# A change to a kernel

A Trainium2 kernel in Tile. Each change is traced through the code before it is run; then its result is given, and at the end why.

## The inputs

From the reference program:

~~~python
D_MODEL = 1024
BATCH = 1
SEQ = 256
DEPTH = 4
CHUNK = 64
Q_BLOCK = 128
N_MIXERS = 3
MLA_HEADS = 16
QK_NOPE = 64
QK_ROPE = 32
V_HEAD = 64
Q_LORA = 384
KV_LORA = 256
ROPE_THETA = 10000.0
CONV_WIDTH = 31
POOL_WINDOWS = (2, 4, 8, 16)
POOL_GROUPS = len(POOL_WINDOWS)
D_FF = 4 * D_MODEL
NORM_EPS = 1e-6
NEG_INF = -1e30
kernel_name = "hybrid_mla_conformer_pool_trunk"
_first_inputs = setup_inputs
_narrow_inputs = setup_inputs
~~~

The reference program's inputs, by name, type and shape:

~~~text
x: float32 [1, 256, 1024]
c: float32 [1, 1024]
positions: int32 [1, 256]
ada_w: float32 [4, 1024, 6144]
ada_b: float32 [4, 6144]
norm_g: float32 [4, 4, 1024]
mla_w_dq: float32 [2, 1024, 384]
mla_q_norm_g: float32 [2, 384]
mla_w_uq: float32 [2, 384, 1536]
mla_w_dkv: float32 [2, 1024, 288]
mla_kv_norm_g: float32 [2, 256]
mla_w_ukv: float32 [2, 256, 2048]
mla_w_o: float32 [2, 1024, 1024]
conv_w_pw1: float32 [1, 1024, 2048]
conv_b_pw1: float32 [1, 2048]
conv_w_dw: float32 [1, 31, 1024]
conv_b_dw: float32 [1, 1024]
conv_ln_g: float32 [1, 1024]
conv_ln_b: float32 [1, 1024]
conv_w_pw2: float32 [1, 1024, 1024]
conv_b_pw2: float32 [1, 1024]
pool_w: float32 [1, 4, 256, 256]
pool_b: float32 [1, 4, 256]
pool_scale: float32 [1, 1024]
ffn_w1: float32 [4, 1024, 4096]
ffn_w2: float32 [4, 4096, 1024]
~~~

## The kernel

This version passes the check below.

~~~python
import math
from contextlib import ExitStack
import numpy as np
import concourse.bass as bass
import concourse.tile as tile
from concourse import mybir
from concourse.masks import make_identity
from concourse._compat import with_exitstack
F32 = mybir.dt.float32
F32R = mybir.dt.float32r
I32 = mybir.dt.int32
BF16 = mybir.dt.bfloat16
AF = mybir.ActivationFunctionType
ALU = mybir.AluOpType
AX = mybir.AxisListType
PSUM = bass.MemoryType.PSUM
P = 128
D = 1024
S = 256
NT = S // P
KT = D // P
DEPTH = 4
HEADS = 16
NOPE = 64
ROPE = 32
VH = 64
QL = 384
KVL = 256
QKD = NOPE + ROPE
CHUNK = 64
CW = 31
EPS = 1e-6
NEG = -1e30
HG = 4
NG = HEADS // HG
NFC = 16
SCALE = 1.0 / math.sqrt(QKD)
NRAW = 5
NADA = 4
NHL = 6
GFREE = 2
CF = 15
@with_exitstack
def tile_trunk(ctx: ExitStack, tc: tile.TileContext, x, cT, pos, invf, ada_w, ada_bg,
               w_dkv, w_dq, q_g, kv_g, w_ukv, w_uq, w_o,
               w_pw1, b_pw1, w_dw, b_dw, ln_g, ln_b, w_pw2, b_pw2,
               pool_w, pool_b, pool_s, pool_band, w1, w2, out, nsub=2 * DEPTH):
    nc = tc.nc
    V = nc.vector
    A = nc.scalar
    G = nc.gpsimd
    T = nc.tensor
    cp = ctx.enter_context(tc.tile_pool(name="cp", bufs=1))
    raws = ctx.enter_context(tc.tile_pool(name="raws", bufs=NRAW))
    araws = ctx.enter_context(tc.tile_pool(name="araws", bufs=NADA))
    his = ctx.enter_context(tc.tile_pool(name="his", bufs=NHL))
    los = ctx.enter_context(tc.tile_pool(name="los", bufs=NHL))
    act = ctx.enter_context(tc.tile_pool(name="act", bufs=1))
    tmp = ctx.enter_context(tc.tile_pool(name="tmp", bufs=2))
    sm = ctx.enter_context(tc.tile_pool(name="sm", bufs=4))
    ps = ctx.enter_context(tc.tile_pool(name="ps", bufs=1, space=PSUM))
    dr = ctx.enter_context(tc.tile_pool(name="dr", bufs=3, space=bass.MemoryType.DRAM))
    def bank(tag, name):
        return ps.tile([P, 512], F32, tag=tag, name=name, bufs={"y": 4, "h": 3, "ada": 1}[tag])
    ctx.enter_context(tc.manual_schedule(engines={mybir.EngineType.SP}))
    ct_in = cp.tile([P, KT], F32, name="ct_in")
    nc.sync.dma_start(ct_in, cT)
    xs = cp.tile([P, NT, D], F32, name="xs")
    pos_sb = cp.tile([P, NT], I32, name="pos_sb")
    bg = cp.tile([P, 2, 512], F32, name="bg")
    G.memset(bg, 0.0)
    ident = cp.tile([P, P], F32, name="ident")
    make_identity(nc, ident)
    mhalf = cp.tile([P, 1], F32, name="mhalf")
    G.memset(mhalf, -0.5)
    ones_c = cp.tile([P, 32], F32, name="ones_c")
    G.memset(ones_c, 1.0)
    ones_f = cp.tile([33, P], F32, name="ones_f")
    G.memset(ones_f, 1.0)
    ones_r = cp.tile([1, P], F32R, name="ones_r")
    V.tensor_copy(ones_r, ones_f[0:1])
    c_act = cp.tile([P, KT, 32], F32, name="c_act")
    A.activation(c_act, ct_in.unsqueeze(2).to_broadcast([P, KT, 32]), AF.Silu)
    def rsqrt_eps(*ms):
        v = sm.tile([P, 1], F32, tag="v", name="v")
        if len(ms) == 3:
            e = sm.tile([P, 1], F32, tag="v", name="e")
            G.tensor_scalar(e, ms[0], ms[1], None, ALU.add)
            ms = (e, ms[2])
        if len(ms) == 1:
            G.tensor_scalar(v, ms[0], EPS, None, ALU.add)
        else:
            G.tensor_scalar(v, ms[0], ms[1], EPS, ALU.add, ALU.add)
        r = sm.tile([P, 1], F32, tag="r", name="r")
        gate["pow"] = G.tensor_tensor(r, v, mhalf, op=ALU.pow)
        return r
    def sq(src, n, acc):
        junk = tmp.tile([P, 512], BF16, tag="junk", name="junk", bufs=1)
        A.activation(junk[:, :src.shape[-1]], src, AF.Square, scale=1.0 / math.sqrt(n),
                     accum_out=acc)
    gate = {"act": None, "dve": None, "pool": None, "pe": None, "free": 0}
    def nosync(ins, behind):
        tc.add_manual_dep(ins.ins, behind.ins.name,
                          mybir.DependencyInfo(mybir.DependencyClass.NoSync,
                                               mybir.DependencyReason.DATA),
                          reason="after the chain")
    def after(ins, eng):
        if gate[eng] is not None and -12 < gate["free"] <= 0:
            nosync(ins, gate[eng])
    fetched = {}
    def fetch(src):
        raw = raws.tile([P, D], F32, tag="raw", name="raw")[0:src.shape[0], 0:src.shape[1]]
        nc.sync.dma_start(raw, src)
        fetched[(src.tensor.name, src.offset)] = raw
    def load(src, pre=None):
        o = (slice(0, src.shape[0]), slice(0, src.shape[1]))
        key = (src.tensor.name, src.offset)
        if key not in fetched:
            fetch(src)
        raw = fetched.pop(key)
        if pre is not None:
            pre(raw)
        h = his.tile([P, D], F32R, tag="hi", name="hi")[o]
        l = los.tile([P, D], F32R, tag="lo", name="lo")[o]
        after(A.copy(h, raw), "act")
        after(V.tensor_tensor(l, raw, h.bitcast(F32), op=ALU.subtract), "dve")
        gate["free"] -= 1
        return h, l
    rows = {}
    todo = [(i, g, k) for i in range(DEPTH) for g in (0, 2, 1) for k in range(KT)][KT:]
    nfetched = [0]
    units = []
    scope = [None]
    grp = {}
    def ada_fetch(n):
        for _ in range(n):
            if nfetched[0] == len(todo):
                return
            i, g, k = todo[nfetched[0]]
            nfetched[0] += 1
            raw = araws.tile([P, 2048], F32, tag="araw", name="araw")
            nc.sync.dma_start(raw, ada_w[i, g, k])
            units.append((i, g, k, raw))
            if k == 5:
                nc.sync.dma_start(bg[0:P:32], ada_bg[i, g])
    def ada(n, vec=False):
        for _ in range(n):
            if not units:
                ada_fetch(1)
            if not units:
                return
            i, g, k, raw = units.pop(0)
            if k == 0:
                grp.clear()
            if vec:
                ck = c_act[:, k, 0:1]
                first = "acc" not in grp
                if first:
                    grp["acc"] = scope[0].tile([P, 2048], F32, tag="acc", name="acc", bufs=1)
                acc = grp["acc"]
                for h in range(2):
                    sl = slice(D * h, D * h + D)
                    if first:
                        V.tensor_scalar(acc[:, sl], raw[:, sl], ck, None, ALU.mult)
                    else:
                        V.scalar_tensor_tensor(acc[:, sl], raw[:, sl], ck, acc[:, sl],
                                               op0=ALU.mult, op1=ALU.add)
            else:
                ada_mm(c_act[:, k, :], raw, k == KT - 1 and "acc" not in grp)
            if k == KT - 1:
                if "acc" in grp:
                    ada_mm(ones_c, grp["acc"], True)
                row = act.tile([P, 512], F32, tag=f"row{g}", name=f"row{g}",
                               bufs=2 if g == 1 else 1)
                V.tensor_tensor(row, grp["pt"], bg[:, 0], op=ALU.add)
                if g == 1:
                    V.tensor_tensor(row, row, bg[:, 1], op=ALU.mult)
                else:
                    V.scalar_tensor_tensor(row[64:], row[64:], 1.0, bg[64:, 1],
                                           op0=ALU.add, op1=ALU.mult)
                rows[(i, g)] = row
    def ada_mm(lhsT, raw, stop):
        first = "pt" not in grp
        if first:
            grp["pt"] = bank("ada", "adap")
        for j in range(4):
            mm = T.matmul(grp["pt"][32 * j:32 * j + 32, :], lhsT, raw[:, 512 * j:512 * j + 512],
                          start=first, stop=stop)
            if gate["pe"] is not None:
                nosync(mm, gate["pe"])
    def first_fetch(h):
        raw = []
        for q in range(4):
            raw.append(araws.tile([P, 2048], F32, tag="araw", name="araw"))
            nc.sync.dma_start(raw[q], ada_w[0, 0, 4 * h + q])
        return raw
    def first_sums(h, raw):
        pt = bank("ada" if h == 0 else "h", "adaf")
        for q in range(4):
            for kk in range(2):
                for j in range(2):
                    c0 = 1024 * kk + 512 * j
                    p0 = 64 * j + 32 * h
                    T.matmul(pt[p0:p0 + 32, :], c_act[:, 2 * q + kk, :], raw[q][:, c0:c0 + 512],
                             start=(q == 0 and kk == 0), stop=(q == 3 and kk == 1))
        return pt
    def first_rows(h, pt):
        row = rows[(0, 0)]
        s = slice(64 + 32 * h, 96 + 32 * h)
        V.tensor_tensor(row[s], pt[s], bg[s, 0], op=ALU.add)
        a = V.scalar_tensor_tensor(row[s], row[s], 1.0, bg[s, 1], op0=ALU.add, op1=ALU.mult)
        G.partition_broadcast(bct["a"][:, 512 * h:512 * h + 512], row[s.start:s.start + 1, :],
                              channels=P)
        s = slice(32 * h, 32 * h + 32)
        nosync(V.tensor_tensor(row[s], pt[s], bg[s, 0], op=ALU.add), a)
    bct = {}
    def bcast(tag, row, j):
        t = act.tile([P, D], F32, tag=f"bc_{tag}", name=f"bc_{tag}")
        for h in range(2):
            p0 = 32 * (2 * j + h)
            ins = G.partition_broadcast(t[:, 512 * h:512 * h + 512], row[p0:p0 + 1, :], channels=P)
            if tag == "g" and gate["pool"] is not None:
                nosync(ins, gate["pool"])
        bct[tag] = t
    def prep(row):
        bcast("a", row, 1)
        bct["sh"] = row
    def pieces(t):
        return [slice(0, 512), slice(512, 1024)] if t == 0 else \
            [slice(0, 512), slice(512, 768), slice(768, 1024)]
    def cols(ms):
        return [ms[:, n:n + 1] for n in range(ms.shape[-1])]
    def scaled(t):
        xa = tmp.tile([P, D], F32, tag="xa", name="xa")
        pcs = pieces(t)
        ms = sm.tile([P, 3], F32, tag="ms", name="ms")[:, 0:len(pcs)]
        for n, sl in enumerate(pcs):
            sq(xs[:, t, sl], D, ms[:, n:n + 1])
        for h in range(2):
            sl = slice(512 * h, 512 * h + 512)
            V.tensor_tensor(xa[:, sl], xs[:, t, sl], bct["a"][:, sl], op=ALU.mult)
        return xa, ms
    def shifts(h, tag):
        b = bank(tag, "hT_ps")
        for k in range(4):
            T.matmul(b[:, k * P:(k + 1) * P], bct["sh"][32 * h:32 * h + 1, k * P:(k + 1) * P],
                     ones_f[32 * h:32 * h + 1, :], start=(k == 0), stop=False,
                     skip_group_check=True)
        return b
    def prenorm_tok(t, xa, ms):
        r = rsqrt_eps(*cols(ms))
        dg = tmp.tile([P, P], F32, tag="dg", name="dg")
        A.activation(dg, ident, AF.Copy, scale=r)
        bs = []
        for h in range(2):
            b = shifts(h, "y" if t and h else "h")
            for k in range(4):
                kk = 4 * h + k
                mm = T.matmul(b[:, k * P:(k + 1) * P], xa[:, kk * P:(kk + 1) * P], dg,
                              start=False, stop=True, skip_group_check=True)
                if t:
                    gate["pe"] = mm
            bs.append(b.rearrange("p (k t) -> p k t", k=4))
        return bs
    def split_sink():
        hi = act.tile([P, KT, S], F32R, tag="hT_hi", name="hT_hi")
        lo = act.tile([P, KT, S], F32R, tag="hT_lo", name="hT_lo")
        def fill(t, h, b):
            for k0, nk in ((0, 2), (2, 2)) if t and not h else ((0, 4),):
                o = (slice(None), slice(4 * h + k0, 4 * h + k0 + nk), slice(t * P, (t + 1) * P))
                bk = b[:, k0:k0 + nk]
                gate["act"] = A.copy(hi[o], bk)
                gate["dve"] = V.tensor_tensor(lo[o], bk, hi[o].bitcast(F32), op=ALU.subtract)
            gate["free"] = GFREE
        class Sink:
            prepare = staticmethod(scaled)
            bs = {}
            def chain(self, t, xa, ms):
                self.bs[t] = prenorm_tok(t, xa, ms)
            def finish(self, t):
                for h, b in enumerate(self.bs.pop(t)):
                    fill(t, h, b)
        Sink.fill = staticmethod(fill)
        return Sink(), hi, lo
    def start(sink):
        rows[(0, 0)] = bct["sh"] = act.tile([P, 512], F32, tag="row0", name="row0")
        bct["a"] = act.tile([P, D], F32, tag="bc_a", name="bc_a")
        xas, dgs = [], []
        def sums(t):
            ms = sm.tile([P, 3], F32, tag="ms", name="ms")[:, 0:2]
            for n in range(2):
                sq(xs[:, t, 512 * n:512 * n + 512], D, ms[:, n:n + 1])
            r = rsqrt_eps(*cols(ms))
            dg = tmp.tile([P, P], F32, tag="dg", name="dg")
            A.activation(dg, ident, AF.Copy, scale=r)
            dgs.append(dg)
            xas.append(tmp.tile([P, D], F32, tag="xa", name="xa"))
        def channels(h, pt):
            first_rows(h, pt)
            sl = slice(512 * h, 512 * h + 512)
            for t in range(NT):
                xa = V.tensor_tensor(xas[t][:, sl], xs[:, t, sl], bct["a"][:, sl], op=ALU.mult)
            for t in range(NT):
                b = shifts(h, "h")
                for k in range(4):
                    kk = 4 * h + k
                    gate["pe"] = T.matmul(b[:, k * P:(k + 1) * P], xas[t][:, kk * P:(kk + 1) * P],
                                          dgs[t], start=False, stop=True, skip_group_check=True)
                sink.fill(t, h, b.rearrange("p (k t) -> p k t", k=4))
            return xa
        def down_weights(a, b):
            for src, w in ((w_dkv, KVL + ROPE), (w_dq, QL)):
                for k in range(a, b, 2):
                    fetch(src[0].rearrange("p k n -> p (k n)")[:, w * k:w * (k + 2)])
        nc.sync.dma_start(xs[:, 0], x[0])
        nc.sync.dma_start(bg[0:P:32], ada_bg[0, 0])
        rope_tables()
        sums(0)
        raw = first_fetch(0)
        nc.sync.dma_start(xs[:, 1], x[1])
        down_weights(0, 4)
        sums(1)
        pt = first_sums(0, raw)
        raw = first_fetch(1)
        down_weights(4, 8)
        xa = channels(0, pt)
        channels(1, first_sums(1, raw))
        gate.update(act=None, dve=xa, free=0)
    def small_loads():
        nc.sync.dma_start(qgs, q_g.rearrange("j p k -> p j k"))
        nc.sync.dma_start(kgs, kv_g.rearrange("j p k -> p j k"))
        for nm, src in (("b1", b_pw1), ("bd", b_dw), ("lg", ln_g), ("lb", ln_b)):
            nc.sync.dma_start(vecs[nm], src[0])
        nc.sync.dma_start(wd, w_dw[0])
    def postnorm(t, ys, last=False):
        pcs = pieces(t)
        ms = sm.tile([P, 3], F32, tag="ms", name="msy")[:, 0:len(pcs)]
        vs = []
        for n, sl in enumerate(pcs):
            h = sl.start // 512
            hs = slice(sl.start - 512 * h, sl.stop - 512 * h)
            if hs.start == 0:
                v = tmp.tile([P, 512], F32, tag="v", name="v", bufs=3)
            sq(ys[h][:, hs], D, ms[:, n:n + 1])
            V.tensor_tensor(v[:, hs], ys[h][:, hs], bct["g"][:, sl], op=ALU.mult)
            vs.append(v[:, hs])
        r = rsqrt_eps(*cols(ms))
        for sl, v in zip(pcs, vs):
            V.scalar_tensor_tensor(xs[:, t, sl], v, r, xs[:, t, sl], op0=ALU.mult, op1=ALU.add)
            if last:
                nc.sync.dma_start(out[t, :, sl], xs[:, t, sl])
    def boundary(ys, sink, units):
        ada(units)
        for t in range(NT):
            if ys is not None:
                postnorm(t, ys[t], last=sink is None)
            if sink is not None:
                p = sink.prepare(t)
                if t == 1:
                    sink.finish(0)
                sink.chain(t, *p)
        if sink is not None:
            sink.finish(1)
            gate["pool"] = gate["pow"]
    def mm3(o, ah, al, bh, bl, start, stop):
        T.matmul(o, ah, bh, start=start, stop=False, skip_group_check=True)
        T.matmul(o, ah, bl, start=False, stop=False, skip_group_check=True)
        return T.matmul(o, al, bh, start=False, stop=stop, skip_group_check=True)
    def colblock(src, hh, hl, name):
        parts = [load(src[p]) for p in range(2)]
        b = bank("h", name)
        for p, (wh, wl) in enumerate(parts):
            for k in range(4):
                kk = 4 * p + k
                for f in range(2):
                    s = slice(k * 256 + f * P, k * 256 + f * P + P)
                    mm3(b[:, 256 * f:256 * f + 256], wh[:, s], wl[:, s], hh[:, kk], hl[:, kk],
                        start=(kk == 0 and f == 0), stop=(kk == KT - 1))
        return b
    def rowblock(srcs, lh, ll, y, first, last):
        parts = [load(s_) for s_ in srcs]
        ks = range(len(parts))
        if last:
            order = [(k, t, ns) for t in range(NT) for ns in pieces(t) for k in ks]
        else:
            order = [(k, t, ns) for k in ks for t in range(NT) for ns in pieces(0)]
        for k, t, ns in order:
            wh, wl = parts[k]
            ts = slice(t * P, (t + 1) * P)
            n = ns.start // 512
            mm = mm3(y[t][n][:, ns.start - 512 * n:ns.stop - 512 * n], lh[k][:, ts], ll[k][:, ts],
                     wh[:, ns], wl[:, ns], start=(first and k == 0), stop=(last and k == ks[-1]))
            if last:
                gate["pe"] = mm
    def y_banks():
        return [[bank("y", f"y{t}{n}") for n in range(2)] for t in range(NT)]
    def ffn(i, h, units, ahead, mid):
        hh, hl = h
        bcast("g", rows[(i, 1)], 1)
        y = None
        with tc.tile_pool(name=f"ffn{i}", bufs=3) as fp:
            scope[0] = fp
            pend = []
            for c in range(NFC):
                hb = colblock(w1[i, c], hh, hl, "h1")
                r = fp.tile([P, 512], F32, tag="r", name="r", bufs=2)
                A.activation(r, hb, AF.Relu)
                gh = fp.tile([P, 512], F32R, tag="gh", name="gh")
                A.activation(gh, r, AF.Square)
                V.tensor_tensor(r, r, r, op=ALU.mult)
                gl = fp.tile([P, 512], F32R, tag="gl", name="gl")
                gli = V.tensor_tensor(gl, r, gh.bitcast(F32), op=ALU.subtract)
                with tc.issue_after(gli.ins):
                    ada(units[c], vec=True)
                if c == CF:
                    ada_fetch(ahead)
                if c == 12:
                    mid()
                pend.append((c, gh, gl))
                if len(pend) == 2 and c < NFC - 1:
                    if y is None:
                        y = y_banks()
                    cc, gh, gl = pend.pop(0)
                    rowblock([w2[i, 2 * cc + k] for k in range(2)], halves(gh), halves(gl), y,
                             cc == 0, False)
            rowblock([w2[i, 2 * cc + k] for cc in (NFC - 2, NFC - 1) for k in range(2)],
                     halves(pend[0][1]) + halves(pend[1][1]),
                     halves(pend[0][2]) + halves(pend[1][2]), y, False, True)
        return y
    def halves(g):
        return [g[:, 0:S], g[:, S:]]
    cs = cp.tile([P, NT, 2, 16], F32, name="cs")
    sn = cp.tile([P, NT, 2, 16], F32, name="sn")
    def rope_tables():
        nc.sync.dma_start(pos_sb, pos)
        fr = cp.tile([P, 16], F32, name="fr")
        nc.sync.dma_start(fr, invf.to_broadcast([P, 16]))
        pf = sm.tile([P, NT], F32, tag="pf", name="pf")
        V.tensor_copy(pf, pos_sb)
        ang = sm.tile([P, NT, 16], F32, tag="ang", name="ang")
        for t in range(NT):
            V.tensor_scalar(ang[:, t], fr, pf[:, t:t + 1], None, ALU.mult)
        magic = 1.5 * 2.0 ** 23
        kq = sm.tile([P, NT, 16], F32, tag="kq", name="kq")
        for mult in (2.0 ** 12, 1.0):
            full = 2.0 * math.pi * mult
            V.tensor_scalar(kq, ang, 1.0 / full, magic, ALU.mult, ALU.add)
            V.tensor_scalar(kq, kq, magic, None, ALU.subtract)
            rest = full
            for s in range(5):
                if s < 4:
                    q = 2.0 ** (math.floor(math.log2(rest)) - 6)
                    part = math.floor(rest / q) * q
                else:
                    part = rest
                rest -= part
                V.scalar_tensor_tensor(ang, kq, -part, ang, op0=ALU.mult, op1=ALU.add)
        lim = 3.1415925
        V.tensor_scalar(ang, ang, lim, -lim, ALU.min, ALU.max)
        A.activation(sn[:, :, 0], ang, AF.Sin)
        V.tensor_scalar(sn[:, :, 1], sn[:, :, 0], -1.0, None, ALU.mult)
        V.scalar_tensor_tensor(ang, ang, -1.0, ang, op0=ALU.mult, op1=ALU.max)
        V.tensor_scalar(ang, ang, -1.0, math.pi / 2, ALU.mult, ALU.add)
        A.activation(cs[:, :, 0], ang, AF.Sin)
        V.tensor_copy(cs[:, :, 1], cs[:, :, 0])
    def rope(t, src, dst, nh):
        def bc(tab):
            return tab[:, t].unsqueeze(1).to_broadcast([P, nh, 2, 16])
        X = src.rearrange("p h (a f) -> p h a f", a=2)
        a = sm.tile([P, nh, 2, 16], F32, tag=f"ra{nh}", name="ra", bufs=2)
        b = sm.tile([P, nh, 2, 16], F32, tag=f"rb{nh}", name="rb", bufs=2)
        V.tensor_tensor(a, X, bc(cs), op=ALU.mult)
        V.tensor_tensor(b, X, bc(sn), op=ALU.mult)
        V.tensor_tensor(dst[:, :, 0:16], a[:, :, 0], b[:, :, 1], op=ALU.add)
        V.tensor_tensor(dst[:, :, 16:32], a[:, :, 1], b[:, :, 0], op=ALU.add)
    def mla(i, h, units, ahead):
        j = i // 3
        hh, hl = h
        with tc.tile_pool(name=f"mla{i}", bufs=1) as mp:
            qg, kg = qgs[:, j], kgs[:, j]
            qf = [mp.tile([P, NT, HG, QKD + 2], F32, name=f"qf{k}") for k in range(1)]
            kf = [mp.tile([P, NT, HG, QKD + 2], F32, name=f"kf{k}") for k in range(1)]
            for k in range(1):
                G.memset(qf[k][:, :, :, QKD:], 0.0)
                G.memset(kf[k][:, :, :, QKD:], 0.0)
                for t in range(NT):
                    G.memset(qf[k][0:CHUNK, t, :, QKD + t:QKD + t + 1], NEG)
                    G.memset(kf[k][CHUNK:, t, :, QKD + t:QKD + t + 1], 1.0)
            kr = mp.tile([P, NT, 1, ROPE], F32, name="kr")
            def down(src, width, rank, gains, nm):
                hi = mp.tile([P, rank // P, S], F32R, name=f"{nm}_hi")
                lo = mp.tile([P, rank // P, S], F32R, name=f"{nm}_lo")
                bs = [bank("y", f"{nm}{t}") for t in range(NT)]
                for kk in range(KT):
                    if kk % 2 == 0:
                        wh, wl = load(src[:, width * kk:width * (kk + 2)])
                    ws = slice((kk % 2) * width, (kk % 2 + 1) * width)
                    for t in range(NT):
                        ts = slice(t * P, (t + 1) * P)
                        mm3(bs[t][:, :width], hh[:, kk, ts], hl[:, kk, ts],
                            wh[:, ws], wl[:, ws], start=(kk == 0), stop=(kk == KT - 1))
                    if kk == 3:
                        yield None
                for t in range(NT):
                    ms = sm.tile([P, 3], F32, tag="ms", name="msc")
                    sq(bs[t][:, :rank], rank, ms[:, 0:1])
                    r = rsqrt_eps(ms[:, 0:1])
                    cn = tmp.tile([P, D], F32, tag="xa", name="cn")
                    V.tensor_scalar(cn[:, :rank], bs[t][:, :rank], r, None, ALU.mult)
                    if width > rank:
                        rope(t, bs[t][:, rank:width].unsqueeze(1), kr[:, t], 1)
                    b = bank("h", f"{nm}T")
                    for k in range(rank // P):
                        T.transpose(b[:, k * P:(k + 1) * P], cn[:, k * P:(k + 1) * P], ident)
                    for k in range(rank // P):
                        o = (slice(None), k, slice(t * P, (t + 1) * P))
                        bk = b[:, k * P:(k + 1) * P]
                        A.activation(hi[o], bk, AF.Copy, scale=gains[:, k:k + 1])
                        V.scalar_tensor_tensor(lo[o], bk, gains[:, k:k + 1], hi[o].bitcast(F32),
                                               op0=ALU.mult, op1=ALU.subtract)
                yield hi, lo
            dkv = down(w_dkv[j].rearrange("p k n -> p (k n)"), KVL + ROPE, KVL, kg, "ck")
            dq = down(w_dq[j].rearrange("p k n -> p (k n)"), QL, QL, qg, "cq")
            next(dkv)
            next(dq)
            ckh, ckl = next(dkv)
            cqh, cql = next(dq)
            def up_weights(g):
                for src in (w_ukv[j, g], w_uq[j, g][:, :2 * QL], w_uq[j, g][:, 2 * QL:]):
                    fetch(src)
            up_weights(0)
            ada(units[0])
            oh = act.tile([P, KT, S], F32R, tag="hT_hi", name="o_hi")
            ol = act.tile([P, KT, S], F32R, tag="hT_lo", name="o_lo")
            def project(g):
                q_, k_ = qf[0], kf[0]
                if g == 1:
                    ada(units[1])
                v_ = mp.tile([P, NT, HG, VH], F32, tag="v", name="v_sb", bufs=2)
                wh, wl = load(w_ukv[j, g])
                for t in range(NT):
                    b = bank("h", "kv_ps")
                    ts = slice(t * P, (t + 1) * P)
                    for k in range(2):
                        ws = slice(512 * k, 512 * k + 512)
                        mm3(b, ckh[:, k, ts], ckl[:, k, ts], wh[:, ws], wl[:, ws],
                            start=(k == 0), stop=(k == 1))
                    bb = b.rearrange("p (h d) -> p h d", h=HG)
                    A.copy(k_[:, t, :, 0:NOPE], bb[:, :, 0:NOPE])
                    V.tensor_copy(v_[:, t], bb[:, :, NOPE:])
                    G.tensor_copy(k_[:, t, :, NOPE:QKD], kr[:, t].to_broadcast([P, HG, ROPE]))
                wq = [load(w_uq[j, g][:, :2 * QL]), load(w_uq[j, g][:, 2 * QL:])]
                if g + 1 < NG:
                    up_weights(g + 1)
                for t in range(NT):
                    b = bank("h", "q_ps")
                    ts = slice(t * P, (t + 1) * P)
                    for k in range(3):
                        wh, wl = wq[k // 2]
                        ws = slice(QL * (k % 2), QL * (k % 2) + QL)
                        mm3(b[:, :QL], cqh[:, k, ts], cql[:, k, ts], wh[:, ws], wl[:, ws],
                            start=(k == 0), stop=(k == 2))
                    bb = b[:, :QL].rearrange("p (h d) -> p h d", h=HG)
                    A.copy(q_[:, t, :, 0:NOPE], bb[:, :, 0:NOPE])
                    rope(t, bb[:, :, NOPE:], q_[:, t, :, NOPE:QKD], HG)
                kT = mp.tile([P, HG, S], F32, tag="kT", name="kT", bufs=1)
                qT = mp.tile([P, HG, S], F32, tag="qT", name="qT", bufs=1)
                n = QKD + 2
                for s_, d_, cpy in ((k_, kT, A.copy), (q_, qT, V.tensor_copy)):
                    for h2 in range(2):
                        b = bank("h", "qkT_ps")
                        for e in range(2):
                            for t in range(NT):
                                c0 = e * S + t * P
                                T.transpose(b[0:n, c0:c0 + P], s_[:, t, 2 * h2 + e, :], ident)
                        cpy(d_[0:n, 2 * h2:2 * h2 + 2, :],
                            b[0:n, :].rearrange("p (e t) -> p e t", e=2))
                return kT, qT, v_
            def scores(g, kT, qT, v_, tag="y"):
                n = QKD + 2
                p0 = mp.tile([P, HG, P], F32, tag="p0", name="p0")
                p1 = mp.tile([P, HG, S], F32, tag="p1", name="p1")
                mx = sm.tile([P, NT, HG], F32, tag="mx", name="mx")
                nm = sm.tile([P, NT, HG], F32, tag="nm", name="nm")
                su = sm.tile([P, NT, HG], F32, tag="su", name="su")
                rc = sm.tile([P, NT, HG], F32, tag="rc", name="rc")
                for t, hs in ((0, (0, 1, 2, 3)), (1, (0, 1)), (1, (2, 3))):
                    b = bank(tag, "s_ps")
                    w = P * (t + 1)
                    pr = p0 if t == 0 else p1
                    for e, h in enumerate(hs):
                        T.matmul(b[:, e * w:(e + 1) * w], qT[0:n, h, t * P:(t + 1) * P],
                                 kT[0:n, h, 0:w], start=(e == 0), stop=True,
                                 skip_group_check=True)
                    hsl = slice(hs[0], hs[-1] + 1)
                    V.tensor_reduce(mx[:, t, hsl], b.rearrange("p (e k) -> p e k", k=w),
                                    axis=AX.X, op=ALU.max)
                    V.tensor_scalar(nm[:, t, hsl], mx[:, t, hsl], -SCALE, None, ALU.mult)
                    for e, h in enumerate(hs):
                        A.activation(pr[:, h, :], b[:, e * w:(e + 1) * w], AF.Exp, scale=SCALE,
                                     bias=nm[:, t, h:h + 1], accum_out=su[:, t, h:h + 1])
                    V.reciprocal(rc[:, t, hsl], su[:, t, hsl])
                    for h in hs:
                        V.tensor_scalar(pr[:, h, :], pr[:, h, :], rc[:, t, h:h + 1], None, ALU.mult)
                return g, p0, p1, v_
            def values(g, p0, p1, v_, tag="y"):
                ptA = mp.tile([P, HG, S], F32, tag="ptA", name="ptA")
                ptB = mp.tile([P, HG, P], F32, tag="p0", name="ptB")
                for src, c0, dst, cpy in ((p0, 0, ptA[:, :, 0:P], A.copy),
                                          (p1, 0, ptA[:, :, P:], V.tensor_copy),
                                          (p1, P, ptB, A.copy)):
                    b = bank(tag, "pT_ps")
                    for h in range(HG):
                        T.transpose(b[:, h * P:(h + 1) * P], src[:, h, c0:c0 + P], ident)
                    cpy(dst, b.rearrange("p (h t) -> p h t", h=HG))
                b = bank(tag, "o_ps")
                for pr in range(2):
                    for e in range(2):
                        h = 2 * pr + e
                        T.matmul(b[64 * e:64 * e + 64, pr * S:pr * S + S], v_[:, 0, h, :],
                                 ptA[:, h, :], start=(pr == 0), stop=False, skip_group_check=True)
                    for e in range(2):
                        h = 2 * pr + e
                        T.matmul(b[64 * e:64 * e + 64, pr * S + P:pr * S + S], v_[:, 1, h, :],
                                 ptB[:, h, :], start=False, stop=True, skip_group_check=True)
                o = (slice(None), slice(2 * g, 2 * g + 2), slice(None))
                bb = b.rearrange("p (a t) -> p a t", a=2)
                A.copy(oh[o], bb)
                V.tensor_tensor(ol[o], bb, oh[o].bitcast(F32), op=ALU.subtract)
            def out_rows(g):
                rowblock([w_o[j, 2 * g + k] for k in range(2)],
                         [oh[:, 2 * g + k] for k in range(2)],
                         [ol[:, 2 * g + k] for k in range(2)], y, g == 0, False)
            cur = project(0)
            for g in range(NG - 1):
                sc = scores(g, *cur)
                cur = project(g + 1)
                values(*sc)
                ada(units[2 + g])
            y = y_banks()
            sc = scores(NG - 1, *cur, tag="h")
            values(*sc, tag="h")
            ada(units[5])
            if (i, 2) in rows:
                prep(rows[(i, 2)])
            bcast("g", rows[(i, 1)], 0)
            out_rows(0)
            out_rows(1)
            ada_fetch(ahead)
            rowblock([w_o[j, 4 + k] for k in range(4)], [oh[:, 4 + k] for k in range(4)],
                     [ol[:, 4 + k] for k in range(4)], y, False, True)
        return y
    def conv(i, h, units, ahead):
        j = i // 3
        hh, hl = h
        with tc.tile_pool(name=f"conv{i}", bufs=1) as vp:
            scope[0] = vp
            i32 = vp.tile([P, 32], F32, name="i32")
            V.tensor_tensor(i32, ident[:, 0:32], ident[:, 32:64], op=ALU.add)
            V.tensor_tensor(i32, i32, ident[:, 64:96], op=ALU.add)
            V.tensor_tensor(i32, i32, ident[:, 96:128], op=ALU.add)
            up = [vp.tile([P, 288], F32, name=f"up{k}") for k in range(3)]
            for k in range(3):
                G.memset(up[k][:, 0:30], 0.0)
                G.memset(up[k][:, 286:288], 0.0)
            ctok = [[bank("y", f"ctok{t}{n}") for n in range(2)] for t in range(NT)]
            def taps(m, u4, dg, c0, w):
                b = bank("h", "dw_ps")
                for mm in range(8):
                    for q in range(4):
                        T.matmul(b[32 * q:32 * q + 32, 0:w], dg[:, mm, q, :],
                                 u4[:, q, mm + c0:mm + c0 + w], start=(mm == 0), stop=(mm == 7))
                uc = vp.tile([P, S], F32, tag="uc", name="uc", bufs=2)
                A.activation(uc[:, 0:w], b[:, 0:w], AF.Identity, bias=vecs["bd"][:, m:m + 1])
                for t in range(w // P):
                    T.transpose(ctok[c0 // P + t][m // 4][:, (m % 4) * P:(m % 4) * P + P],
                                uc[:, t * P:(t + 1) * P], ident)
            def diags(m):
                dg = vp.tile([P, 8, 4, 32], F32, tag="dg", name="dg", bufs=2)
                V.tensor_tensor(dg, wd[:, m].rearrange("p (a b) -> p a b", a=8).unsqueeze(3)
                                .to_broadcast([P, 8, 4, 32]),
                                i32.unsqueeze(1).unsqueeze(1).to_broadcast([P, 8, 4, 32]),
                                op=ALU.mult)
                return dg
            def spread_taps(m, ud):
                u4 = vp.tile([P, 4, 264], F32, tag="u4", name="u4", bufs=3)
                for jj in range(4):
                    nc.sync.dma_start(u4[32 * jj:32 * jj + 32],
                                      ud[:, :, 8 * jj:8 * jj + 264].rearrange("b r t -> r b t"))
                return m, u4
            pend, dgs, uds = [], [], []
            for m in range(2):
                for p in range(2):
                    fetch(w_pw1[j, m, p])
            for m in range(KT):
                if m + 2 < KT:
                    for p in range(2):
                        fetch(w_pw1[j, m + 2, p])
                hb = colblock(w_pw1[j, m], hh, hl, "pw1")
                sg = vp.tile([P, S], F32, tag="sg", name="sg", bufs=2)
                A.activation(sg, hb[:, S:], AF.Sigmoid, bias=vecs["b1"][:, 8 + m:9 + m])
                u = up[m % 3]
                V.scalar_tensor_tensor(u[:, 30:286], hb[:, :S], vecs["b1"][:, m:m + 1], sg,
                                       op0=ALU.add, op1=ALU.mult)
                ud = dr.tile([4, 32, 288], F32, tag="ud", name="ud")
                nc.sync.dma_start(ud.rearrange("b r t -> (b r) t"), u)
                uds.append((m, ud))
                if m > 0:
                    pend.append(spread_taps(*uds.pop(0)))
                if m > 0:
                    dgs.append(diags(m - 1))
                if len(pend) == 2:
                    taps(*pend.pop(0), dgs.pop(0), 0, S)
                ada(units[m], vec=True)
            pend.append(spread_taps(*uds.pop(0)))
            dgs.append(diags(KT - 1))
            for t in range(NT):
                for p, dg in zip(pend, dgs):
                    taps(*p, dg, t * P, P)
            prep(rows[(i, 2)])
            bcast("g", rows[(i, 1)], 0)
            sh_ = act.tile([P, KT, S], F32R, tag="hT_hi", name="s_hi")
            sl_ = act.tile([P, KT, S], F32R, tag="hT_lo", name="s_lo")
            un = []
            for t in range(NT):
                st = sm.tile([P, 2, 6], F32, tag="st", name="st")
                for n in range(2):
                    V.bn_stats(st[:, n], ctok[t][n])
                mv = sm.tile([P, 2], F32, tag="mv", name="mv")
                V.bn_aggr(mv, st)
                r = rsqrt_eps(mv[:, 1:2])
                xn = tmp.tile([P, D], F32, tag="xa", name="un")
                for n in range(2):
                    V.tensor_scalar(xn[:, 512 * n:512 * n + 512], ctok[t][n], mv[:, 0:1], r,
                                    ALU.subtract, ALU.mult)
                un.append(xn)
            ada(units[8])
            y = y_banks()
            b2h, b2l = load(b_pw2[j])
            for t in range(NT):
                for n in range(2):
                    ns = slice(512 * n, 512 * n + 512)
                    T.matmul(y[t][n], ones_r, b2h[:, ns], start=True, stop=False, skip_group_check=True)
                    T.matmul(y[t][n], ones_r, b2l[:, ns], start=False, stop=False, skip_group_check=True)
            for g in range(4):
                b = bank("h", "sT_ps")
                for k in range(2):
                    for t in range(NT):
                        kk = 2 * g + k
                        T.transpose(b[:, k * S + t * P:k * S + t * P + P],
                                    un[t][:, kk * P:(kk + 1) * P], ident)
                sv = vp.tile([P, 4, 264], F32, tag="u4", name="sv", bufs=3)
                sv = sv.rearrange("p a b -> p (a b)")[:, 0:2 * S].rearrange("p (a b) -> p a b", a=2)
                for k in range(2):
                    kk = 2 * g + k
                    A.activation(sv[:, k], b[:, k * S:(k + 1) * S], AF.Silu,
                                 scale=vecs["lg"][:, kk:kk + 1], bias=vecs["lb"][:, kk:kk + 1])
                o = (slice(None), slice(2 * g, 2 * g + 2), slice(None))
                V.tensor_copy(sh_[o], sv)
                V.tensor_tensor(sl_[o], sv, sh_[o].bitcast(F32), op=ALU.subtract)
            for g in range(2):
                rowblock([w_pw2[j, 2 * g + k] for k in range(2)],
                         [sh_[:, 2 * g + k] for k in range(2)],
                         [sl_[:, 2 * g + k] for k in range(2)], y, False, False)
            ada_fetch(ahead)
            rowblock([w_pw2[j, 4 + k] for k in range(4)], [sh_[:, 4 + k] for k in range(4)],
                     [sl_[:, 4 + k] for k in range(4)], y, False, True)
        return y
    def pool_consts(pp, j):
        psc = pp.tile([P, D], F32, name="psc")
        nc.sync.dma_start(psc, pool_s[j].to_broadcast([P, D]))
        band = pp.tile([P, 4, NT, P + 16], F32, name="band")
        nc.sync.dma_start(band, pool_band)
        shb = pp.tile([P, D], F32, name="shb")
        for h in range(2):
            G.partition_broadcast(shb[:, 512 * h:512 * h + 512],
                                  bct["sh"][32 * h:32 * h + 1, :], channels=P)
        return psc, band, shb
    def pool(i, head, consts, units, ahead):
        j = i // 3
        psc, band, shb = consts
        if True:
            def gains(raw):
                r = raw.rearrange("p (g k d) -> p g k d", g=2, k=2)
                for g in range(2):
                    sl = 512 * gains.n + 256 * g
                    V.tensor_tensor(r[:, g], r[:, g],
                                    psc[:, sl:sl + 256].unsqueeze(1).to_broadcast([P, 2, 256]),
                                    op=ALU.mult)
                gains.n += 1
            gains.n = 0
            def gain_row(raw):
                V.tensor_tensor(raw, raw, psc[0:1, :], op=ALU.mult)
            for k in range(2):
                fetch(pool_w[j, k])
            fetch(pool_b[j])
            hs = []
            class Sink:
                prepare = staticmethod(scaled)
                def chain(self, t, xa, ms):
                    r = rsqrt_eps(*cols(ms))
                    for h in range(2):
                        sl = slice(512 * h, 512 * h + 512)
                        V.scalar_tensor_tensor(xa[:, sl], xa[:, sl], r, shb[:, sl],
                                               op0=ALU.mult, op1=ALU.add)
                    hs.append(xa)
                def finish(self, t):
                    pass
            head(Sink())
            for k in range(2):
                fetch(w1[i, 0, k])
            ada(units)
            wp = [load(pool_w[j, k], gains) for k in range(2)]
            bh, bl = load(pool_b[j], gain_row)
            prep(rows[(i, 2)])
            bcast("g", rows[(i, 1)], 0)
            ph = act.tile([P, KT, S], F32R, tag="hT_hi", name="p_hi")
            pl = act.tile([P, KT, S], F32R, tag="hT_lo", name="p_lo")
            for g in range(4):
                b = bank("h", "pT_ps")
                for t, (c0, w) in enumerate(((0, P + 16), (P, P))):
                    for k in range(2):
                        kk = 2 * g + k
                        T.matmul(b[:, S * k + c0:S * k + c0 + w], hs[t][:, kk * P:(kk + 1) * P],
                                 band[:, g, t, 0:w], start=(t == 0 and k == 0), stop=(t == 1),
                                 skip_group_check=True)
                kg = slice(2 * g, 2 * g + 2)
                b = b.rearrange("p (k t) -> p k t", k=2)
                A.copy(ph[:, kg], b)
                V.tensor_tensor(pl[:, kg], b, ph[:, kg].bitcast(F32), op=ALU.subtract)
            y = y_banks()
            for t in range(NT):
                ts = slice(t * P, (t + 1) * P)
                for n in range(2):
                    ns = slice(512 * n, 512 * n + 512)
                    T.matmul(y[t][n], ones_r, bh[:, ns], start=True, stop=False, skip_group_check=True)
                    T.matmul(y[t][n], ones_r, bl[:, ns], start=False, stop=False, skip_group_check=True)
                for g in range(4):
                    for k in range(2):
                        a, b = wp[g // 2]
                        ws = slice((2 * (g % 2) + k) * 256, (2 * (g % 2) + k) * 256 + 256)
                        kk = 2 * g + k
                        mm3(y[t][g // 2][:, 256 * (g % 2):256 * (g % 2) + 256], ph[:, kk, ts],
                            pl[:, kk, ts], a[:, ws], b[:, ws], start=False, stop=(k == 1))
        return y
    MIX = {0: ([3, 3, 3, 3, 2, 2], 0, 0), 1: ([0, 1, 1, 1, 1, 0, 0, 0, 4], 4, 4),
           2: (4, 4, 0), 3: ([1, 1, 1, 1, 0, 0], 4, 0)}
    spread = [0, 2, 1, 2, 1, 1, 2, 1, 1, 2, 1, 1, 1, 0, 0, 0]
    FF = {0: (spread, 0, 4), 1: (spread, 4, 4), 2: ([0] + [1] * 8 + [0] * 7, 0, 4),
          3: ([0] * 16, 0, 0)}
    qgs = cp.tile([P, q_g.shape[0], 3], F32, name="qgs")
    kgs = cp.tile([P, kv_g.shape[0], 2], F32, name="kgs")
    vecs = {nm: cp.tile([P, w], F32, name=f"cv_{nm}")
            for nm, w in (("b1", 16), ("bd", 8), ("lg", 8), ("lb", 8))}
    wd = cp.tile([P, KT, 32], F32, name="wd")
    y = consts = None
    for s in range(nsub + 1):
        i, m = s // 2, s % 2
        sched = (FF if m else MIX).get(i)
        def head(sink):
            boundary(y, sink, sched[1])
        if s == nsub:
            boundary(y, None, 0)
        elif m == 0 and i % 3 == 2:
            y = pool(i, head, consts, sched[0], sched[2])
            pp.close()
        else:
            sink, hi, lo = split_sink()
            if s == 0:
                start(sink)
                small_loads()
            else:
                head(sink)
            if m:
                if i % 3 == 1:
                    pp = ExitStack()
                    pool_p = pp.enter_context(tc.tile_pool(name=f"pool{i + 1}", bufs=1))
                def mid():
                    if i + 1 < DEPTH:
                        prep(rows[(i + 1, 0)])
                    if i % 3 == 1:
                        nonlocal consts
                        consts = pool_consts(pool_p, (i + 1) // 3)
                y = ffn(i, (hi, lo), sched[0], sched[2], mid)
            else:
                y = (mla if i % 3 == 0 else conv)(i, (hi, lo), sched[0], sched[2])
def layout(inp):
    def f(a):
        return np.ascontiguousarray(np.asarray(a))
    n = {k: np.asarray(v) for k, v in inp.items()}
    o = {}
    o["x"] = f(n["x"].reshape(NT, P, D))
    o["cT"] = f(n["c"].reshape(KT, P).T)
    o["pos"] = f(n["positions"].reshape(NT, P).T)
    o["invf"] = (np.float32(10000.0) ** (-np.arange(0, ROPE, 2, dtype=np.float32)
                                         / np.float32(ROPE))).astype(np.float32).reshape(1, 16)
    order = [0, 1, 2, 5, 3, 4]
    o["ada_w"] = f(n["ada_w"].reshape(DEPTH, KT, P, 6, D)[:, :, :, order]
                   .reshape(DEPTH, KT, P, 3, 2 * D).transpose(0, 3, 1, 2, 4))
    first = n["ada_w"][0].reshape(4, 2, P, 6, 2, 512)[:, :, :, [0, 1]]
    o["ada_w"][0, 0] = first.transpose(4, 0, 2, 1, 3, 5).reshape(KT, P, 2 * D)
    b = n["ada_b"].reshape(DEPTH, 6, D)[:, order].reshape(DEPTH, 3, 4, 512)
    g = n["norm_g"].reshape(DEPTH, 4, 2, 512)
    bgv = np.zeros((DEPTH, 3, 4, 2, 512), np.float32)
    bgv[:, :, :, 0] = b
    bgv[:, 0, 2:, 1] = g[:, 0]
    bgv[:, 1, :2, 1] = g[:, 1]
    bgv[:, 1, 2:, 1] = g[:, 3]
    bgv[:, 2, 2:, 1] = g[:, 2]
    o["ada_bg"] = bgv
    nm = n["mla_w_dq"].shape[0]
    o["w_dkv"] = f(n["mla_w_dkv"].reshape(nm, KT, P, KVL + ROPE).transpose(0, 2, 1, 3))
    o["w_dq"] = f(n["mla_w_dq"].reshape(nm, KT, P, QL).transpose(0, 2, 1, 3))
    o["q_g"] = f(n["mla_q_norm_g"].reshape(nm, 3, P).transpose(0, 2, 1))
    o["kv_g"] = f(n["mla_kv_norm_g"].reshape(nm, 2, P).transpose(0, 2, 1))
    o["w_ukv"] = f(n["mla_w_ukv"].reshape(nm, 2, P, NG, 512).transpose(0, 3, 2, 1, 4)
                   .reshape(nm, NG, P, 1024))
    o["w_uq"] = f(n["mla_w_uq"].reshape(nm, 3, P, NG, QL).transpose(0, 3, 2, 1, 4)
                  .reshape(nm, NG, P, 1152))
    o["w_o"] = f(n["mla_w_o"].reshape(nm, KT, P, D))
    ncv = n["conv_w_pw1"].shape[0]
    o["w_pw1"] = f(n["conv_w_pw1"].reshape(ncv, 2, 4, P, 2, KT, P).transpose(0, 5, 1, 3, 2, 4, 6)
                   .reshape(ncv, KT, 2, P, D))
    o["b_pw1"] = f(n["conv_b_pw1"].reshape(ncv, 16, P).transpose(0, 2, 1))
    wdw = np.zeros((ncv, 32, D), np.float32)
    wdw[:, :CW] = n["conv_w_dw"]
    o["w_dw"] = f(wdw.reshape(ncv, 4, 8, KT, 4, 32).transpose(0, 1, 5, 3, 2, 4)
                  .reshape(ncv, P, KT, 32))
    o["b_dw"] = f(n["conv_b_dw"].reshape(ncv, KT, P).transpose(0, 2, 1))
    o["ln_g"] = f(n["conv_ln_g"].reshape(ncv, KT, P).transpose(0, 2, 1))
    o["ln_b"] = f(n["conv_ln_b"].reshape(ncv, KT, P).transpose(0, 2, 1))
    o["w_pw2"] = f(n["conv_w_pw2"].reshape(ncv, KT, P, D))
    o["b_pw2"] = f(n["conv_b_pw2"].reshape(ncv, 1, D))
    npl = n["pool_w"].shape[0]
    o["pool_w"] = f(n["pool_w"].reshape(npl, 2, 2, 2, P, 256).transpose(0, 1, 4, 2, 3, 5)
                    .reshape(npl, 2, P, D))
    o["pool_b"] = f(n["pool_b"].reshape(npl, 1, D))
    o["pool_s"] = f(n["pool_scale"].reshape(npl, 1, D))
    band = np.zeros((4, S, S), np.float32)
    for g in range(4):
        for t in range(S):
            n_ = min(t + 1, 2 << g)
            band[g, t - n_ + 1:t + 1, t] = np.float32(1.0) / np.float32(n_)
            band[g, t, t] -= np.float32(1.0)
    o["pool_band"] = np.zeros((P, 4, NT, P + 16), np.float32)
    o["pool_band"][:, :, 0] = band[:, :P, :P + 16].transpose(1, 0, 2)
    o["pool_band"][:, :, 1, :P] = band[:, P:, P:].transpose(1, 0, 2)
    o["w1"] = f(n["ffn_w1"].reshape(DEPTH, 2, 4, P, NFC, 256).transpose(0, 4, 1, 3, 2, 5)
                .reshape(DEPTH, NFC, 2, P, D))
    o["w2"] = f(n["ffn_w2"].reshape(DEPTH, 4 * KT, P, D))
    return o
_OUT = (NT, P, D)
def kernel(**inputs):
    import concourse.bacc as _bacc
    import concourse.tile as _tile
    from concourse import mybir as _mybir
    from concourse.bass_utils import run_bass_kernel_spmd as _run
    nc = _bacc.Bacc("TRN2", target_bir_lowering=False, num_devices=1)
    arrays, args = {}, []
    for name, a in layout(inputs).items():
        arrays[f"in_{name}_dram"] = a
        args.append(nc.dram_tensor(f"in_{name}_dram", a.shape, _mybir.dt.from_np(a.dtype),
                                   kind="ExternalInput").ap())
    args.append(nc.dram_tensor("out_0_dram", _OUT, _mybir.dt.from_np(np.dtype("float32")),
                               kind="ExternalOutput").ap())
    with _tile.TileContext(nc, schedule_with_timeline_sim=True) as tc:
        tile_trunk(tc, *args)
    r = _run(nc, [arrays], core_ids=[0])
    return r.results[0]["out_0_dram"].reshape(1, S, D)
~~~

## The check

Each version is built for the chip and then run in the instruction-level simulator with its race detector on. The run must end, and the outputs must be finite and agree with the reference within bounds. A version can fail by a data race, a semaphore race, a deadlock, NaN or inf, wrong values, a read of memory that it has not written, or a refusal by the build. The simulator fills memory that was never written with NaN and refuses most reads of bytes that still belong to an earlier tile. Tile gives a tile its slot at its first write; tiles of one tag take their slots in the order in which the code first writes them, while other ready work may be reordered; a deadlock over slots is found when the kernel is built.

## Change 1, to the kernel above

~~~diff
--- before.py
+++ after.py
@@ -77,6 +77,12 @@
     G.memset(ones_c, 1.0)
     ones_f = cp.tile([33, P], F32, name="ones_f")
     G.memset(ones_f, 1.0)
+    pick = cp.tile([40, 8], F32R, name="pick")
+    V.tensor_copy(pick, ident[0:40, 64:72])
+    V.tensor_copy(pick[0:8], ident[0:8, 0:8])
+    V.tensor_copy(pick[32:40], ident[32:40, 32:40])
+    sh_cols = cp.tile([P, 40], F32, name="sh_cols")
+    G.memset(sh_cols, 0.0)
     ones_r = cp.tile([1, P], F32R, name="ones_r")
     V.tensor_copy(ones_r, ones_f[0:1])
     c_act = cp.tile([P, KT, 32], F32, name="c_act")
@@ -225,6 +231,22 @@
     def prep(row):
         bcast("a", row, 1)
         bct["sh"] = row
+    def shift_rows():
+        row = bct["sh"]
+        b = bank("h", "sh_ps")
+        for k in range(KT):
+            p0 = 32 * (k // 4)
+            T.matmul(b[:, k:k + 1], row[p0:p0 + 1, (k % 4) * P:(k % 4 + 1) * P],
+                     ones_f[p0:p0 + 1, 0:1], start=(k == 0), stop=(k == KT - 1),
+                     skip_group_check=True)
+        A.copy(sh_cols.rearrange("p (a k) -> p a k", k=8)[:, 0:5:4],
+               b[:, 0:8].unsqueeze(1).to_broadcast([P, 2, 8]))
+        b2 = bank("h", "shT_ps")
+        T.transpose(b2[0:40, 0:P], sh_cols, ident)
+        st = act.tile([40, P], F32R, tag="shT", name="shT")
+        A.copy(st, b2[0:40, 0:P])
+        V.tensor_tensor(st[32:40], b2[32:40, 0:P], st[32:40].bitcast(F32), op=ALU.subtract)
+        bct["shT"] = st
     def pieces(t):
         return [slice(0, 512), slice(512, 1024)] if t == 0 else \
             [slice(0, 512), slice(512, 768), slice(768, 1024)]
@@ -242,6 +264,10 @@
         return xa, ms
     def shifts(h, tag):
         b = bank(tag, "hT_ps")
+        if "shT" in bct:
+            T.matmul(b, bct["shT"], pick[:, 4 * h:4 * h + 4].unsqueeze(2).to_broadcast([40, 4, P]),
+                     start=True, stop=False, skip_group_check=True)
+            return b
         for k in range(4):
             T.matmul(b[:, k * P:(k + 1) * P], bct["sh"][32 * h:32 * h + 1, k * P:(k + 1) * P],
                      ones_f[32 * h:32 * h + 1, :], start=(k == 0), stop=False,
@@ -435,13 +461,13 @@
         nc.sync.dma_start(pos_sb, pos)
         fr = cp.tile([P, 16], F32, name="fr")
         nc.sync.dma_start(fr, invf.to_broadcast([P, 16]))
-        pf = sm.tile([P, NT], F32, tag="pf", name="pf")
+        pf = sm.tile([P, NT], F32, tag="pf", name="pf", bufs=1)
         V.tensor_copy(pf, pos_sb)
-        ang = sm.tile([P, NT, 16], F32, tag="ang", name="ang")
+        ang = sm.tile([P, NT, 16], F32, tag="ang", name="ang", bufs=1)
         for t in range(NT):
             V.tensor_scalar(ang[:, t], fr, pf[:, t:t + 1], None, ALU.mult)
         magic = 1.5 * 2.0 ** 23
-        kq = sm.tile([P, NT, 16], F32, tag="kq", name="kq")
+        kq = sm.tile([P, NT, 16], F32, tag="kq", name="kq", bufs=1)
         for mult in (2.0 ** 12, 1.0):
             full = 2.0 * math.pi * mult
             V.tensor_scalar(kq, ang, 1.0 / full, magic, ALU.mult, ALU.add)
@@ -643,6 +669,7 @@
             ada(units[5])
             if (i, 2) in rows:
                 prep(rows[(i, 2)])
+                shift_rows()
             bcast("g", rows[(i, 1)], 0)
             out_rows(0)
             out_rows(1)
@@ -718,6 +745,7 @@
                 for p, dg in zip(pend, dgs):
                     taps(*p, dg, t * P, P)
             prep(rows[(i, 2)])
+            shift_rows()
             bcast("g", rows[(i, 1)], 0)
             sh_ = act.tile([P, KT, S], F32R, tag="hT_hi", name="s_hi")
             sl_ = act.tile([P, KT, S], F32R, tag="hT_lo", name="s_lo")
@@ -813,6 +841,7 @@
             wp = [load(pool_w[j, k], gains) for k in range(2)]
             bh, bl = load(pool_b[j], gain_row)
             prep(rows[(i, 2)])
+            shift_rows()
             bcast("g", rows[(i, 1)], 0)
             ph = act.tile([P, KT, S], F32R, tag="hT_hi", name="p_hi")
             pl = act.tile([P, KT, S], F32R, tag="hT_lo", name="p_lo")
@@ -878,6 +907,8 @@
                 def mid():
                     if i + 1 < DEPTH:
                         prep(rows[(i + 1, 0)])
+                        if (i + 1) % 3 != 2:
+                            shift_rows()
                     if i % 3 == 1:
                         nonlocal consts
                         consts = pool_consts(pool_p, (i + 1) // 3)
~~~

### Trace

1. The hunks in order.
- Hunk 1: new `cp` tiles `pick` [40, 8] F32R (three VectorE copies from `ident`) and `sh_cols` [128, 40] F32 (GpSimd memset 0).
- Hunk 2: new `shift_rows`: two "h" banks (`sh_ps`, `shT_ps`), 8 matmuls, a transpose, `st` [40, 128] F32R under tag `shT` in `act` (bufs 1), `bct["shT"]`.
- Hunk 3: `shifts` uses one matmul `shT` × `pick` once `"shT" in bct`.
- Hunk 4: `pf`, `ang`, `kq` go to bufs=1.
- Hunks 5 to 8: `shift_rows()` after `prep` in `mla`, `conv`, `pool`, and in `mid` unless the next layer is the pool.

2. `pick`. `ident[0:40, 64:72]` holds only off-diagonal entries, so all 40 rows become 0. Rows 0..7 then receive I8 from `ident[0:8, 0:8]`, and rows 32..39 receive I8 from `ident[32:40, 32:40]`. Start partitions are 0 and 32, the same on both sides. All bytes are written, by copies that round to F32R as `ones_r` does.

3. The matmul loop of `shift_rows`.
- k=0: `row[0:1, 0:128]` × `ones_f[0:1, 0:1]` goes to `b[:, 0:1]`, `start=True`.
- k=3: `row[0:1, 384:512]` goes to column 3.
- k=4: p0=32, `row[32:33, 0:128]` × `ones_f[32:33, 0:1]` goes to column 4, `start=False`.
- k=7: `row[32:33, 384:512]` goes to column 7.

Values: k=0 writes all four quadrants and clears the bank's bits, so columns 1..7 overwrite. Column k holds shift channels 128k..128k+127. `ones_f` has 33 partitions, so row 32 exists.

4. Do these eight matmuls share a row tile? The Trainium skill, "TensorE: Matmul & The Clock Gate", states that the tile row follows the start partition of `lhsT` and `rhs`. It also states that small-K matmuls in distinct row groups run concurrently. With K=1, k=0..3 sit in row tile 0 and k=4..7 in row tile 32.

All eight write `b`, one bank, all 128 partitions, so the same bank × quadrant. k=3 and k=4 are neighbours on TensorE and neither reads what the other writes. The Trainium skill, "PSUM — Partial Sum Buffer", states that different row tiles cannot access one bank at the same time and that software must synchronise them. It reports that such writes raise a collision error or give silently wrong sums at 1 to 2 columns.

What orders k=4 behind k=3? Tile gives two TensorE instructions queue order only, which is insufficient across row tiles. The diff adds no dependency, and no instruction lies between the two. Program-order start does not keep the writes apart.

The old `shifts(h, tag)` takes a fresh bank per h, with all four matmuls at partition 32h, so each row tile had its own bank. The new loop merges both tiles into one bank. This is an unguarded PSUM bank conflict on every call.

5. When is it first met? `rows[(0, 2)]` needs `todo` units 0..7, group (0, 2), since layer 0 group 0 is dropped by `[KT:]`. `mla` of layer 0 runs 3+3+3+3+2+2 = 16 units, so `(0, 2) in rows` holds. `shift_rows` first runs at the end of layer 0's attention, before `out_rows(0)`.

6. The copy to `sh_cols`. The rearrange gives [128, 5, 8], and `[:, 0:5:4]` picks a=0 and a=4, which are columns 0..7 and 32..39. The source is `b[:, 0:8]` broadcast to [128, 2, 8], all of it written in step 3. Columns 8..31 keep the memset zeros. The transpose gives `b2[0:40, 0:128]` with rows 0..7 and 32..39 holding the shift and the rest zero. Every partition read by `A.copy(st, b2[0:40, 0:P])` is written.

7. The split. `st` rows 0..7 and 32..39 first hold hi = round(shift). The subtract replaces rows 32..39 with shift − hi. It has one PSUM input and one SBUF input, both starting at partition 32. Input and output overlap exactly, element for element. Tile orders it after the copy, both by data and by bank.

8. The new `shifts` matmul. `lhsT` is [40, 128] and the moving operand is [40, 4, 128] with step 0 innermost, giving 512 columns, one bank. out[m, k·128+tok] = st[4h+k, m] + st[32+4h+k, m] = hi + lo of channel (4h+k)·128+m, which matches the old value. `start=True` sets the bits on all 512 columns, so the `start=False` matmuls of `prenorm_tok` accumulate. Both operands are F32R, and the column count is even. On a zero-step F32R moving operand the Trainium skill does not say; the builder's check is not printed and is left unguessed.

9. Is `shT` ever stale?
- `start` runs before any `shift_rows` and takes the old path.
- FFN heads use the `shT` made in the mixer from `rows[(i, 2)]`. For layer 3, `MIX[3]` gives 4 units and `FF[2]` gives 8. The units taken before FFN 0 are 16. FF0 adds 16, giving 32. MIX1 adds 4+8, giving 44. FF1 adds 4+16, giving 64. Pool adds 4+4, giving 72, and FF2 brings it to 80.
- Group (3, 2) spans units 72..79, so it is complete before `mla` 3 and the guard holds.
- `mid` skips `shift_rows` only for i=1, where the pool's sink uses `shb` and never calls `shifts`. `pool` then refreshes `shT`.

Each use sees the right row.

10. Slots. Tag "h" has 3 banks. In `mid` at c=12, `hb` has been read by the Relu already traced, and `sh_ps` frees after its copy, which waits on nothing later. In `mla` the "h" banks of `values` have their readers traced earlier. The single `shT` slot's old readers, the `shifts` matmuls of the preceding head, come before the new write. No cycle forms.

11. Hunk 4. `pf`, `ang` and `kq` are each allocated once in `rope_tables`, which is called once, so one slot suffices. It saves 3×(32+128+128) = 864 bytes. The additions are 32 + 160 + 512 = 704 bytes per partition, so SBUF use falls slightly.

12. Weighing. Values, initialisation, slots and space close in steps 2, 3, 6, 7 and 9 to 11. The zero-step F32R operand rests on an unprinted builder check and cannot carry the verdict. The conflict of step 4 holds on every schedule: k=3 in row tile 0 and k=4 in row tile 32 write one bank back to back with queue order only. The forecast is a PSUM bank conflict reported as a data race at the first `shift_rows`, in layer 0's `mla`.

Verdict before the run: it fails with a data race (chance of passing: 24 in 100).

### Result

The version failed with a data race.

~~~text
PsumBankConflict: PSUM bank conflict (core 0): PE WRITE(sh_ps_1347) and the earlier PE WRITE(sh_ps_1347) both use PSUM bank 1, partitions 0-31, and nothing orders them: the earlier instruction is PE instruction #560 and engine PE is only synchronized with PE instructions through #541. PSUM collision: two Tensor Engine matmuls from different row tiles (stationary operands at SBUF partitions 0 and 32, tiling mode 32x128) write the same PSUM bank quadrant (partitions 0-127 and 0-127) without ordering. The PE array runs different row tiles of one tiling mode concurrently; on trn2 this is NRT error 1004 (PSUM_COLLISION) at 4 or more fp32 columns per matmul and silently wrong sums at 1-2 columns.
Prior Instruction I-1351 :  PE Matmult out=[dt.float32@sh_ps_1347_set+3:[[512, 128], [1, 1]]] in=[dt.float32@ones_f_101_set:[[128, 1], [1, 1]], dt.float32@row2_873_set+384:[[512, 1], [1, 128]]] start_tensor_calc=False stop_tensor_calc=False tile_size=(32, 128) tile_position=(0, 0) 
Current Instruction I-1352 :  PE Matmult out=[dt.float32@sh_ps_1347_set+4:[[512, 128], [1, 1]]] in=[dt.float32@ones_f_101_set+4096:[[128, 1], [1, 1]], dt.float32@row2_873_set+16384:[[512, 1], [1, 128]]] start_tensor_calc=False stop_tensor_calc=False tile_size=(32, 128) tile_position=(32, 0) 
~~~

## Trying a fix

Step 4 found this fault: `sh_ps_1347`+3 is k=3 in row tile 0 and +4 is k=4 in row tile 32, PE writes to PSUM bank 1 without ordering. A repair has to give each row tile its own bank, as the old `shifts` path does; no other printed loop mixes them.

~~~diff
--- before.py
+++ after.py
@@ -234,12 +234,13 @@
     def shift_rows():
         row = bct["sh"]
-        b = bank("h", "sh_ps")
-        for k in range(KT):
-            p0 = 32 * (k // 4)
-            T.matmul(b[:, k:k + 1], row[p0:p0 + 1, (k % 4) * P:(k % 4 + 1) * P],
-                     ones_f[p0:p0 + 1, 0:1], start=(k == 0), stop=(k == KT - 1),
-                     skip_group_check=True)
-        A.copy(sh_cols.rearrange("p (a k) -> p a k", k=8)[:, 0:5:4],
-               b[:, 0:8].unsqueeze(1).to_broadcast([P, 2, 8]))
+        for h in range(2):
+            b = bank("h", f"sh_ps{h}")
+            p0 = 32 * h
+            for k in range(4):
+                T.matmul(b[:, k:k + 1], row[p0:p0 + 1, k * P:(k + 1) * P],
+                         ones_f[p0:p0 + 1, 0:1], start=(k == 0), stop=(k == 3),
+                         skip_group_check=True)
+            A.copy(sh_cols.rearrange("p (a k) -> p a k", k=8)[:, 0:5:4, 4 * h:4 * h + 4],
+                   b[:, 0:4].unsqueeze(1).to_broadcast([P, 2, 4]))
         b2 = bank("h", "shT_ps")
         T.transpose(b2[0:40, 0:P], sh_cols, ident)
~~~

Each bank now receives matmuls from one row tile, and its reuse waits for the ScalarE copy. The two copies fill columns 0..3 with 32..35, then 4..7 with 36..39, so the transpose sees the same values. Tag "h" must supply three successive tiles from three banks; each copy depends on no later tile, so no slot cycle follows. The failing version already built with the zero-step F32R operand; its values in the simulator remain the main risk. Chance of passing: 88 in 100.

The patched version passed the check.

The run confirms that one "h" bank per row tile removes the conflict and that the outputs agree with the reference in the simulator; the patched version was not run on a chip. The patch cures the fault and keeps the change whole. It adds a third "h" tile and a second ScalarE copy into `sh_cols` to each `shift_rows` call. The try was too strict in saying that a repair has to give each row tile its own bank: the rule also allows one bank if the second row tile's matmuls wait until the first's have completed (not run). The run settles the forecast's main risk, the values of the zero-step F32R operand, in the simulator.

## Why change 1 failed

The deciding rule comes from the message and from the Trainium skill, "PSUM — Partial Sum Buffer": different row tiles of one tiling mode may not write one bank × quadrant at once, and software must order them. These matmuls write one column each, so on a chip the sums could be wrong without any error (not run). Before the change, each `shifts` call kept to one `h` and took its own bank.

The trace in hindsight. Step 4 decided it and holds: it named the very pair of matmuls that the message prints. The name `row2_873` fits step 5's call in layer 0's `mla`. Step 9 has two slips that leave its conclusion standing: `mid` also skips `shift_rows` for i=3, where no layer follows, and `MIX[3]` gives 4 more units in its head. Steps 8 and 11 rested on unprinted matter: the builder's handling of the zero-step F32R moving operand, and the 8 bytes of `pf` counted as a padded 32. The runs settle step 8's doubt for the build and the simulator: the failing version built, and the patched version ran with that `pick` matmul unchanged. Its behaviour on a chip is not run. The runs show no second fault.

To carry over. When small-K matmuls are merged into one PSUM bank, list the start partition of each one's operands. If they fall in different row tiles of one tiling mode and write the same bank × quadrant, TensorE queue order does not keep the writes apart.
